# A change to a kernel

A Trainium2 kernel in Tile. Each change is traced through the code before it is run; then its result is given, and at the end why.

## The inputs

From the reference program:

~~~python
D_MODEL = 1024
BATCH = 1
SEQ = 256
DEPTH = 1
CHUNK = 64
N_META = 16
BLOCK = math.gcd(N_META, CHUNK)
N_MIXERS = 2
N_LAYERS_A = (DEPTH + N_MIXERS - 1) // N_MIXERS
N_LAYERS_B = DEPTH // N_MIXERS
EPS = 1e-6
D_FF = 2816
A_HEADS = 8
A_DK = D_MODEL // 2 // A_HEADS
A_DV = D_MODEL // A_HEADS
A_CONV = 4
A_QK = A_HEADS * A_DK
A_V = A_HEADS * A_DV
A_COLS = 2 * A_QK + 2 * A_V + 2 * A_HEADS
B_HEADS = 8
B_DK = 128
B_DV = D_MODEL // B_HEADS
B_F = B_HEADS * B_DK
B_I = B_HEADS * B_DV
B_COLS = 2 * B_F + 2 * B_I
DEPTH_2 = 2
N_A_LAYERS = DEPTH_2 // 2
N_B_LAYERS = DEPTH_2 - N_A_LAYERS
NEG_INF = -1e30
GDN_QK_HEADS = 8
GDN_V_HEADS = 16
GDN_HEAD_DIM = 128
GDN_QK_DIM = GDN_QK_HEADS * GDN_HEAD_DIM
GDN_V_DIM = GDN_V_HEADS * GDN_HEAD_DIM
GDN_CONV_DIM = 2 * GDN_QK_DIM + GDN_V_DIM
GDN_IN_DIM = GDN_CONV_DIM + GDN_V_DIM + 2 * GDN_V_HEADS
GDN_CONV_WIDTH = 4
GDN_CHUNK = 64
SWA_Q_HEADS = 16
SWA_KV_HEADS = 4
SWA_GROUP = SWA_Q_HEADS // SWA_KV_HEADS
SWA_WINDOW = 128
def setup_inputs(seed=0):
    out = dict(first_inputs(seed))
    for name, value in second_inputs(seed + 1).items():
        if name != "x":
            out[name + "_2"] = value
    return out
def setup_inputs(seed=0):
    import zlib
    import numpy as np
    out = dict(_drawn_inputs(seed))
    spreads = {}
    factors = {'a_conv_b': 3.451,
     'a_norm_w_2': 4.205,
     'a_out_norm_w_2': 6.774,
     'kv_norm_w_2': 8.0,
     'b_norm_w_2': 8.0,
     'b_sinks_2': 197.091,
     'ffn_norm_w_2': 4.184,
     'ffn_conv_b_2': 4.063,
     'final_norm_w_2': 22.533,
     'rel_bias_table_2': 3.201}
    for name, (base, spread) in spreads.items():
        noise = np.random.default_rng([zlib.crc32(name.encode()), seed]).standard_normal(out[name].shape)
        drawn = base * np.exp(spread * noise) if base else spread * noise
        out[name] = jnp.asarray(drawn.astype(out[name].dtype))
    for name, factor in factors.items():
        out[name] = (out[name] * factor).astype(out[name].dtype)
    return out
~~~

## The kernel

This version passes the check below. Parts that the changes do not touch are left out, as marked.

~~~python
import math
from contextlib import ExitStack, contextmanager
import numpy as np
import concourse.bass as bass
import concourse.tile as tile
from concourse import mybir
from concourse._compat import with_exitstack
F32 = mybir.dt.float32
F32R = mybir.dt.float32r
I32 = mybir.dt.int32
AF = mybir.ActivationFunctionType
ALU = mybir.AluOpType
AX = mybir.AxisListType
PSUM = bass.MemoryType.PSUM
DRAM = bass.MemoryType.DRAM
D = 1024
KD = 8
NM = 16
SEQ = 256
TT = NM + SEQ
KF = 22
EPS = 1e-6
NEG = -1e30
G_COL = 0
AC_W = 96
AC_B = AC_W + 32
GC_W = AC_B + 8
FC_W = GC_W + 128
FC_B = FC_W + 2 * 132
WO_C = FC_B + 88
NCOL = WO_C + 1
LOOK = 3
INVERT_COST = 55.0
GD_ORDER = [(kind, m) for kind, a, b in (("k", 0, 8), ("q", 0, 4), ("z", 0, 8), ("q", 4, 8), ("z", 8, 16), ("v", 0, 16))
            for m in range(a, b)]
K_ID = 0
K_TRI = 128
K_ML = 256
NKC = 512
class Weave:
    def __init__(self, pe, dve):
        self.pe, self.fill_dve = pe, dve
        self.now = self.dve = self.block = self.pool = 0.0
        self.done, self.fillers, self.chains, self.active, self.delayed = set(), [], [], [], []
        self.free = [0.0] * 8
    def mark(self, *name):
        self.done.add(name)
    def work(self, d, after=0.0):
        self.dve = max(self.dve, self.now + after) + d
        return self.dve
    def later(self, gen, t):
        self.delayed.append([t, gen])
    def gate(self, depth):
        while self.now < self.free[-depth]:
            yield self.free[-depth]
    def step(self):
# ... lines 57 to 71 left out
        return False
    def advance(self, c, pool):
        try:
            cost, lat, d = next(c[1])
            self.now += cost
            c[0] = (self.work(d) if d else self.now) + lat
        except StopIteration:
            pool.remove(c)
    def need(self, name):
        while name not in self.done:
            ready = [c for c in self.delayed if c[0] <= self.now]
            if ready:
                self.advance(ready[0], self.delayed)
            elif not self.step():
                self.now = min([c[0] for c in self.delayed] + [self.block])
    def run(self, conc):
        while self.chains or self.active or self.delayed or self.fillers:
            for c in list(self.chains):
                if len(self.active) < conc and all(d in self.done for d in c[0]):
                    self.active.append([self.now, c[1]])
                    self.chains.remove(c)
            pick = None
            for pool in (self.delayed, self.active):
                for c in pool:
                    if pick is None and c[0] <= self.now:
                        pick = (c, pool)
            if pick is not None:
                self.advance(*pick)
            elif not self.step():
                self.now = min([c[0] for c in self.delayed + self.active] + [self.block])
@with_exitstack
def stack_kernel(ctx, tc, w, xt, cols, rows, gw, baw, rel, kc, kb, out):
    nc = tc.nc
    V, S, P_, T_ = nc.vector, nc.scalar, nc.gpsimd, nc.tensor
    const = ctx.enter_context(tc.tile_pool(name="const", bufs=1))
    wraw = ctx.enter_context(tc.tile_pool(name="wraw", bufs=4))
    wspl = ctx.enter_context(tc.tile_pool(name="wspl", bufs=5))
    act_p = ctx.enter_context(tc.tile_pool(name="act", bufs=1))
    wk = ctx.enter_context(tc.tile_pool(name="wk", bufs=2))
    sm = ctx.enter_context(tc.tile_pool(name="sm", bufs=2))
    pp = ctx.enter_context(tc.tile_pool(name="pp", bufs=1, space=PSUM))
    rot = [0]
    def ps_mm(tag=None):
        if tag is None:
            rot[0] += 1
            tag = "st" if rot[0] % 3 == 0 else "mm"
        return pp.tile([128, 512], F32, name=tag, tag=tag, bufs=2 if tag == "st" else 4)
    def ps_ax():
        return pp.tile([128, 512], F32, name="ax", tag="ax", bufs=2)
    def after(first, then):
        tc.add_manual_dep(then.ins, first.ins.name,
                          mybir.DependencyInfo(mybir.DependencyClass.NoSync, mybir.DependencyReason.DATA),
                          reason="order")
    lastw, lastmm = [None], [None]
    state = {"next": 0, "half": {}, "extra": None, "end": 0}
    NH = 2 * w.shape[0]
    whole = {}
    def in_extra(u):
        return state["extra"] is not None and u < state["end"] and u % 8 in (1, 4, 7)
    def load_half(u, raw=None):
        if raw is None:
            raw = whole.get(u)
            if raw is None:
                raw = wraw.tile([128, 1024], F32, name="raw", tag="raw")
# ... lines 136 to 140 left out
        hi = pool.tile([128, 1024], F32R, name="whi", tag="whi")
        lo = pool.tile([128, 1024], F32R, name="wlo", tag="wlo")
# ... lines 143 to 149 left out
    def more_weights(first, tiles):
        with tc.tile_pool(name="wx", bufs=3) as pool:
            state["extra"], state["end"] = pool, (first + tiles) // 8
            yield
            state["extra"] = None
    def ahead(cur, want):
        while state["next"] < NH and state["next"] <= want:
            u = state["next"]
            extra = in_extra(u)
            live = [v for v in range(cur, u) if state["half"][v][2] is (state["extra"] if extra else wspl)]
            if u > cur and len(live) >= (3 if extra else 5):
                break
            load_half(u)
            state["next"] += 1
    def wtile(base, i):
        t = base + i
        hf = t // 8
        u = hf
        for _ in range(LOOK):
            u += 1
            while u in whole:
                u += 1
        ahead(hf, u)
        hi, lo, _ = state["half"][hf]
        c = (t % 8) * 128
        return hi[:, c:c + 128], None if lo is None else lo[:, c:c + 128]
    h = act_p.tile([128, KD, TT], F32, name="h")
    xh = act_p.tile([128, KD, TT], F32R, name="xh")
    xl = act_p.tile([128, KD, TT], F32R, name="xl")
    colt = const.tile([128, NCOL], F32, name="colt")
    kct = const.tile([128, NKC], F32, name="kct")
    rowt = const.tile([128, 64], F32, name="rowt")
    nc.sync.dma_start(out=colt[:, 0:96], in_=cols[:, 0:96])
    raw0 = wraw.tile([128, 1024], F32, name="raw", tag="raw")
# ... lines 184 to 188 left out
    for u in range(1, 4):
        raws.append(wraw.tile([128, 1024], F32, name="raw", tag="raw"))
# ... lines 191 to 193 left out
    ident = kct[:, K_ID:K_ID + 128]
    tri = kct[:, K_TRI:K_TRI + 128]
    ml_mask = kct[:, K_ML:K_ML + 256]
    ones = const.tile([128, 128], F32, name="ones")
    V.memset(ones, 1.0)
    epsc = const.tile([128, 2], F32, name="epsc")
    V.memset(epsc[:, 0:1], EPS)
    V.memset(epsc[:, 1:2], 4.0 * EPS)
    dm0 = const.tile([128, 1], F32, name="dm0")
    S.activation(out=dm0, in_=epsc[:, 0:1], func=AF.Silu)
# ... lines 204 to 206 left out
    def consts():
        nc.sync.dma_start(out=kct[:, 128:], in_=kc[:, 128:])
        nc.sync.dma_start(out=colt[:, 96:], in_=cols[:, 96:])
    def gcol(i, k):
        return colt[:, G_COL + i * 8 + k:G_COL + i * 8 + k + 1]
    def mm3(ps, wt, x, first, last):
        hi, lo = wt
        xhh, xll = x
        T_.matmul(ps, hi, xhh, start=first, stop=False)
        T_.matmul(ps, hi, xll, start=False, stop=False)
        lastmm[0] = T_.matmul(ps, lo, xhh, start=False, stop=last)
    def proj_m(base, m, kt, rhs, T, tag=None):
        ps = ps_mm(tag)[:, :T]
        for k in range(kt):
            mm3(ps, wtile(base, m * kt + k), rhs(k), k == 0, k == kt - 1)
        return ps
# ... lines 223 to 242 left out
    def rsqrt_dve(v, n, pool):
        y = pool.tile([128, n], F32, name="rq_y")
        t = pool.tile([128, n], F32, name="rq_t")
# ... lines 246 to 255 left out
    def warm(ps, n, dep=None):
        for _ in range(n):
            ins = T_.matmul(ps[:, 0:128], ones, ones, start=True, stop=True)
            if dep is not None:
                after(dep, ins)
    class Norm:
        def __init__(self, T, pe=False):
            self.T = T
            self.pe = [ps_ax(), ps_ax()] if pe else None
            self.acc = wk.tile([128, TT], F32, name="acc", tag="acc", bufs=2)
            self.n = 0
        def add(self, src, warm=True):
            a = self.acc[:, :self.T]
            if self.pe is not None:
                sq = wk.tile([128, TT], F32, name="sq", tag="sq", bufs=3)
# ... lines 271 to 277 left out
            else:
                sq = wk.tile([128, TT], F32, name="sq", tag="sq", bufs=3)
# ... lines 280 to 285 left out
            if self.n == 4 and warm:
                d = sm.tile([128, 1], F32, name="dmy", tag="dmy")
                S.activation(out=d, in_=a[:, 0:1], func=AF.Sqrt)
        def finish(self, half=False, act=True, fill=(0, 0)):
            T = self.T
# ... lines 291 to 294 left out
            sd = sm.tile([128, 3], F32, name="sd", tag="sd")
# ... lines 296 to 312 left out
            if act:
                S.activation(out=sd[:, :n], in_=sd[:, :n], func=AF.Sqrt)
                rt = sm.tile([128, 3], F32, name="rt", tag="rt", bufs=3)
# ... lines 316 to 325 left out
            rb = wk.tile([128, TT], F32, name="rb", tag="rb", bufs=2)
# ... lines 327 to 329 left out
    def prep(k, gi, t0):
        hk = h[:, k, t0:]
        S.activation(out=xh[:, k, t0:], in_=hk, func=AF.Identity, scale=gcol(gi, k))
        V.scalar_tensor_tensor(out=xl[:, k, t0:], in0=hk, scalar=gcol(gi, k),
                               in1=xh[:, k, t0:].bitcast(F32), op0=ALU.mult, op1=ALU.subtract)
    def prep_full(k, gi, t0, rb):
        hk = h[:, k, t0:]
        T = TT - t0
        xn = wk.tile([128, TT], F32, name="xn", tag="sq", bufs=3)
        V.scalar_tensor_tensor(out=xn[:, :T], in0=hk, scalar=gcol(gi, k), in1=rb[:, :T],
                               op0=ALU.mult, op1=ALU.mult)
        S.copy(xh[:, k, t0:], xn[:, :T])
        V.tensor_tensor(out=xl[:, k, t0:], in0=xn[:, :T], in1=xh[:, k, t0:].bitcast(F32), op=ALU.subtract)
    def rescale(gi, t0, rb):
        for k in range(KD):
            prep_full(k, gi, t0, rb)
    def xrhs(t0):
        return lambda k: (xh[:, k, t0:], xl[:, k, t0:])
    def split(dh, dl, src):
        S.copy(dh, src)
        V.tensor_tensor(out=dl, in0=src, in1=dh.bitcast(F32), op=ALU.subtract)
    def down(base, kt, rhs, T, t0, post, fin, group=0, pss=None):
        if post is None:
            def evac(m, ps):
                V.tensor_tensor(out=h[:, m, t0:], in0=ps, in1=h[:, m, t0:], op=ALU.add)
                fin(m)
# ... lines 356 to 359 left out
        with tc.tile_pool(name="yg", bufs=1) as yp:
            yg = yp.tile([128, KD, TT], F32, name="yg")
            def evac(m, ps):
                nrm.add(ps)
                S.activation(out=yg[:, m, :T], in_=ps, func=AF.Identity, scale=gcol(gi, m))
            proj(base, KD, kt, rhs, T, evac, group)
            _, rb = nrm.finish(half, fill=(3, 8))
            for m in range(KD):
                t = wk.tile([128, TT], F32, name="t1", tag="t1", bufs=2)
# ... lines 369 to 371 left out
    def ffn(base, T, t0, rb, conv, post, fin, group=4, gi=None):
        with tc.tile_pool(name="hid", bufs=1) as hp, more_weights(base, 66 * KD):
            hh = hp.tile([128, KF, T], F32R, name="hh")
            hl = hp.tile([128, KF, T], F32R, name="hl")
            pend = {}
            def evac(m, ps):
# ... lines 378 to 380 left out
                t = wk.tile([128, TT], F32, name="fu", tag=f"fu{m % 2}", bufs=3 - m % 2)[:, :T]
                if conv is None:
                    V.tensor_tensor(out=t, in0=ps, in1=rb[:, :T], op=ALU.mult)
                else:
                    c = j + KF * (m % 2)
                    wc = lambda tap: colt[:, FC_W + conv * 132 + tap * 44 + c:FC_W + conv * 132 + tap * 44 + c + 1]
                    if m < group:
                        zr = wk.tile([128, TT], F32, name="zr", tag="sq", bufs=3)[:, :T]
# ... lines 389 to 422 left out
    def fin(m):
        prep(m, 2, 0)
        if m == KD - 1:
            for k in range(KD):
                n1.add(h[:, k, :])
# ... lines 428 to 431 left out
    def lnsig(x, n, pool, dep=None):
        a = pool.tile([128, n], F32, name="lg_a")
        V.scalar_tensor_tensor(out=a, in0=x, scalar=-1.0, in1=x, op0=ALU.mult, op1=ALU.max)
        e = pool.tile([128, n], F32, name="lg_e")
# ... lines 436 to 440 left out
        y = pool.tile([128, n], F32, name="lg_y")
# ... lines 442 to 449 left out
    def fin(m):
        prep(m, 4, NM)
        if m == KD - 1:
            for k in range(KD):
                n2.add(h[:, k, NM:])
    with tc.tile_pool(name="ml", bufs=1) as mp, tc.tile_pool(name="mw", bufs=2) as mq, more_weights(base, 32 * KD):
        qk = mp.tile([128, 8, TT], F32, name="qk")
        va = mp.tile([128, 3, 8, 130], F32, name="va")
        hh = mp.tile([128, 8, SEQ], F32R, name="mhh")
        hl = mp.tile([128, 8, SEQ], F32R, name="mhl")
        P_.memset(va[:, :, :, 128:130], 1.0)
        gwt = mp.tile([128, KD, 16], F32, name="gwt")
        nc.gpsimd.dma_start(out=gwt, in_=gw)
        gwh = mp.tile([128, KD, 16], F32R, name="gwh")
        gwl = mp.tile([128, KD, 16], F32R, name="gwl")
        split(gwh, gwl, gwt)
        def ev_qk(m, ps):
            c = (4, 5, 6, 7, 0, 1, 2, 3)[m]
            zr = wk.tile([128, TT], F32, name="zr", tag="fu0", bufs=3)
            V.tensor_tensor(out=zr, in0=ps, in1=rb, op=ALU.mult)
            wc = lambda tap: colt[:, AC_W + tap * 8 + c:AC_W + tap * 8 + c + 1]
            y = wk.tile([128, TT], F32, name="cy", tag="fu1", bufs=2)
            S.activation(out=y, in_=zr, func=AF.Identity, scale=wc(3), bias=colt[:, AC_B + c:AC_B + c + 1])
            for d in (1, 2, 3):
                V.scalar_tensor_tensor(out=y[:, d:], in0=zr[:, :TT - d], scalar=wc(3 - d), in1=y[:, d:],
                                       op0=ALU.mult, op1=ALU.add)
            lastsilu[0] = S.activation(out=qk[:, c, :], in_=y, func=AF.Silu)
        def ev_v(m, ps):
            vr = wk.tile([128, TT], F32, name="vr", tag="fu0", bufs=3)
            V.tensor_tensor(out=vr, in0=ps, in1=rb, op=ALU.mult)
            pt = ps_ax()
            T_.transpose(pt[:, 0:128], vr[:, NM:NM + 128], ident)
            T_.transpose(pt[:, 128:256], vr[:, NM + 128:], ident)
            T_.transpose(pt[:16, 256:384], vr[:, 0:NM], ident)
            S.copy(va[:, 1:3, m, 0:128], pt[:, 0:256].rearrange("p (a b) -> p a b", a=2))
            S.copy(va[:16, 0, m, 0:128], pt[:16, 256:384])
        proj(base, 4, KD, xrhs(0), TT, ev_v, group=4)
        def vp(m):
            ev_v(m, proj_m(base, vpos[m], KD, xrhs(0), TT))
        def kqp(m):
            ev_qk(m, proj_m(base, kqpos[m], KD, xrhs(0), TT))
# ... lines 491 to 493 left out
        g_sb = mp.tile([128, 3, 16], F32, name="g_sb")
# ... lines 495 to 497 left out
        gr = mp.tile([16, TT], F32, name="gr")
# ... lines 499 to 501 left out
        pgt = ps_ax()
# ... lines 503 to 506 left out
        fx = mp.tile([128, 24], F32, name="fx")
        V.tensor_copy(fx.rearrange("p (a b) -> p a b", a=3), g_sb[:, :, 8:16])
        lg = lnsig(fx, 24, mp)
        lf = mp.tile([128, 3, 8], F32, name="lf")
# ... lines 511 to 522 left out
        F_ = mp.tile([128, 2, 8], F32, name="F_")
        V.tensor_copy(F_, psf[:, 8:24].rearrange("p (a b) -> p a b", a=2))
        G_ = mp.tile([128, 3, 8], F32, name="G_")
# ... lines 526 to 535 left out
        gt = mp.tile([8, TT], F32, name="gt")
        V.tensor_copy(gt, pst[:8, :TT])
        mt = mp.tile([8, TT], F32, name="mt")
# ... lines 539 to 544 left out
        M_ = mp.tile([128, 2, 8], F32, name="M_")
        V.tensor_copy(M_, psm[:, 0:16].rearrange("p (a b) -> p a b", a=2))
        wms, wxs, pns, ogs = {}, {}, {}, {}
        def exp_after(ins):
            after(lastsilu[0], ins)
        def sc(hd):
# ... lines 551 to 558 left out
            wx = mq.tile([128, 384], F32, name="wx", tag="wx", bufs=3)
# ... lines 560 to 564 left out
            wm = mq.tile([16, 256], F32, name="wm", tag="wm", bufs=3)
# ... lines 566 to 572 left out
        def num(hd):
# ... lines 574 to 581 left out
            dn = sm.tile([128, 2], F32, name="dn", tag="dn")
# ... lines 583 to 586 left out
            hb = mq.tile([128, 2, 128], F32, name="hb", tag="hb")
# ... lines 588 to 590 left out
        def fin_head(hd):
            hb = pns.pop(hd)
            pt = ps_ax()
            for i in range(2):
                T_.transpose(pt[:, i * 128:i * 128 + 128], hb[:, i, :], ident)
            y = mq.tile([128, 256], F32, name="my", tag="my")
            V.scalar_tensor_tensor(out=y, in0=ogs.pop(hd), scalar=1.0, in1=pt[:, 0:256], op0=ALU.add, op1=ALU.mult)
            split(hh[:, hd, :], hl[:, hd, :], y)
        def ogp(m):
            ps = proj_m(base, ogpos[m], KD, xrhs(NM), SEQ)
            t = wk.tile([128, TT], F32, name="ot", tag="fu0", bufs=3)
            V.tensor_tensor(out=t[:, :SEQ], in0=ps, in1=rb[:, NM:], op=ALU.mult)
            og = mq.tile([128, SEQ], F32, name="og", tag="og", bufs=6)
            S.activation(out=og, in_=t[:, :SEQ], func=AF.Tanh, scale=0.5)
            ogs[m] = og
# ... lines 606 to 608 left out
        em = mp.tile([128, 2, 8], F32, name="em")
        V.tensor_tensor(out=em, in0=F_, in1=M_, op=ALU.add)
        exp_after(S.activation(out=em, in_=em, func=AF.Exp, scale=-1.0))
# ... lines 612 to 627 left out
    gdr = ctx.enter_context(tc.tile_pool(name="gdr", bufs=1, space=DRAM))
    UG = 4 * 129 * 32
    ud = [gdr.tile([16, UG], F32, name=f"ud{i}") for i in range(2)]
    gcd = gdr.tile([16, 256], F32, name="gcd")
    xyd = [gdr.tile([64, 32, 64], F32, name=f"xyd{i}") for i in range(2)]
    n3 = []
    gv = ctx.enter_context(ExitStack())
    gvp = gv.enter_context(tc.tile_pool(name="gv", bufs=1))
    gx_ = gvp.tile([128, 4096], F32, name="gx", tag="Vn")
# ... lines 637 to 639 left out
    def fin(m):
        S.activation(out=xg[:, m, :], in_=h[:, m, NM:], func=AF.Identity, scale=gcol(6, m))
        if m == 0:
            n3.append(Norm(SEQ, True))
        n3[0].add(h[:, m, NM:])
# ... lines 645 to 648 left out
    with tc.tile_pool(name="gd", bufs=1) as gp, tc.tile_pool(name="gw", bufs=2) as gq:
        def unit():
            return gp.tile([128, SEQ], F32, name="u1k", tag="u1k", bufs=55)
        def unit_r():
            return gp.tile([128, SEQ], F32R, name="u1k", tag="u1k", bufs=55)
        Vn = gvp.tile([128, 2, 16, 128], F32, name="Vn", tag="Vn")
        bat = unit()
        nc.gpsimd.dma_start(out=bat, in_=baw.rearrange("p a b -> p (a b)"))
        pss = ps_mm("mm")
        qT, kT = {}, {}
        def conv4(c, ps, scaled=True):
            if not scaled:
                zr = wk.tile([128, TT], F32, name="zr", tag="sq", bufs=3)[:, :SEQ]
                V.tensor_tensor(out=zr, in0=ps, in1=rb[:, :SEQ], op=ALU.mult)
                ps = zr
            wc = lambda tap: colt[:, GC_W + tap * 32 + c:GC_W + tap * 32 + c + 1]
            y = wk.tile([128, TT], F32, name="gy", tag="fu0", bufs=3)[:, :SEQ]
            S.activation(out=y, in_=ps, func=AF.Copy, scale=wc(3))
            for d in (1, 2, 3):
                V.scalar_tensor_tensor(out=y[:, d:], in0=ps[:, :SEQ - d], scalar=wc(3 - d), in1=y[:, d:],
                                       op0=ALU.mult, op1=ALU.add)
            return y
        pos = {km: i for i, km in enumerate(GD_ORDER)}
        fill = Weave(pe=0.32, dve=0.14)
        nfill = [0]
        def ps_fill(late):
            if not late:
                return ps_mm()
            nfill[0] += 1
            return ps_mm("st") if nfill[0] % 3 else ps_ax()
        tanh0 = [None]
        def tanh_silu(dst, y):
            t = wk.tile([128, TT], F32, name="vs", tag="fu1", bufs=2)[:, :SEQ]
            tanh0[0] = S.activation(out=t, in_=y, func=AF.Tanh, scale=0.5)
            V.scalar_tensor_tensor(out=dst, in0=t, scalar=1.0, in1=y, op0=ALU.add, op1=ALU.mult)
        def ev_qk(m, ps):
            y = conv4((m + 8) % 16, ps, m >= 4)
            dst = unit()
            (kT if m < 8 else qT)[m % 8] = dst
            tanh_silu(dst, y)
            t = fill.work(1.2 if m >= 4 else 1.55)
            fill.free.append(t)
            fill.later(sumsq(m, dst), fill.work(0.34, t + 0.6 - fill.now) + 0.3)
        def sumsq(m, src):
            sq = wk.tile([128, TT], F32, name="sq", tag="sq", bufs=3)
            S.activation(out=sq[:, :SEQ], in_=src, func=AF.Square)
            yield 0.0, 1.0, 0.0
            for i in range(2):
                T_.matmul(pss[:, i * 16 + m:i * 16 + m + 1], sq[:, i * 128:i * 128 + 128], ones[:, 0:1],
                          start=True, stop=True)
            fill.mark("q", m)
            yield 0.43, 0.0, 0.0
        def qkp(m):
            late = ("g",) in fill.done
            yield from fill.gate(3)
            ps = ps_fill(late)[:, :SEQ]
            b0 = base + pos["kq"[m // 8], m % 8] * KD
            for k in range(KD):
                mm3(ps, wtile(b0, k), xrhs(NM)(k), k == 0, k == KD - 1)
                yield
            ev_qk(m, ps)
# ... lines 710 to 722 left out
        def vt(m, y):
            while ("n",) not in fill.done:
                yield 0.0, 0.5, 0.0
            pt = ps_ax()
            for i in range(2):
                T_.transpose(pt[:, i * 128:i * 128 + 128], y[:, i * 128:i * 128 + 128], ident)
            for i in range(2):
                S.activation(out=Vn[:, i, m, :], in_=pt[:, i * 128:i * 128 + 128], func=AF.Copy,
                             scale=nkh[:, i, m // 2:m // 2 + 1])
            fill.mark("v", m)
            yield 0.43, 0.0, 0.0
        bar = gp.tile([32, SEQ], F32, name="bar")
        bab = gp.tile([128, 2, 32], F32, name="bab")
# ... lines 736 to 748 left out
        def gates():
            yield 0.0, 0.8, 0.0
            pbt = ps_ax()
            for i in range(2):
                T_.transpose(pbt[:, i * 32:i * 32 + 32], bar[:, i * 128:i * 128 + 128], ident[:32, :32])
            V.tensor_copy(bab, pbt[:, 0:64].rearrange("p (a b) -> p a b", a=2))
            yield 0.2, 0.3, 0.2
            fill.mark("b")
        ssk = gp.tile([128, 2, 8], F32, name="ssk")
        nq2 = gp.tile([128, 2, 8], F32, name="nq2")
        nk = gp.tile([128, 2, 8], F32, name="nk")
        nkh = gp.tile([128, 2, 8], F32, name="nkh")
        rk2 = gp.tile([128, 2, 8], F32, name="rk2")
        ax_ = gp.tile([128, 2, 16], F32, name="ax_")
        ea = gp.tile([128, 16], F32, name="ea")
        gg = gp.tile([128, 2, 16], F32, name="gg")
        bt = gp.tile([128, 2, 16], F32, name="bt")
        cc = gp.tile([128, 2, 16], F32, name="cc")
        cn = gp.tile([128, 2, 16], F32, name="cn")
        gc = gp.tile([128, 2, 16], F32, name="gc")
        gx = gp.tile([128, 16], F32, name="gx")
        def norms():
            psv = pss[:, 0:32].rearrange("p (a b) -> p a b", a=2)
            V.tensor_scalar(out=ssk, in0=psv[:, :, 0:8], scalar1=4.0 * EPS, scalar2=None, op0=ALU.add)
            sskf = ssk.rearrange("p a b -> p (a b)")
            rk = rsqrt_dve(sskf, 16, gp)
            V.tensor_tensor(out=nk.rearrange("p a b -> p (a b)"), in0=sskf, in1=rk, op=ALU.mult)
            V.tensor_scalar(out=nkh, in0=nk, scalar1=0.5, scalar2=None, op0=ALU.mult)
            V.reciprocal(rk2.rearrange("p a b -> p (a b)"), sskf)
            fill.mark("n")
            yield 0.0, 0.0, 2.4
        def norms_q():
            psv = pss[:, 0:32].rearrange("p (a b) -> p a b", a=2)
            V.tensor_scalar(out=nq2, in0=psv[:, :, 8:16], scalar1=4.0 * EPS, scalar2=4.0 * 128.0 * EPS,
                            op0=ALU.add, op1=ALU.mult)
            yield 0.0, 0.0, 0.1
            fill.mark("nq")
        gct = gp.tile([16, SEQ], F32, name="gct")
        gcb = {}
        def gload(vh):
            if vh < 16:
                gcb[vh] = unit()
                nc.sync.dma_start(out=gcb[vh], in_=bass.AP(tensor=gcd.tensor, offset=gcd.offset + 256 * vh,
                                                           ap=[[0, 128], [1, 256]]))
        def gates2():
            V.tensor_tensor(out=ax_, in0=bab[:, :, 16:32],
                            in1=rowt[:, 16:32].unsqueeze(1).to_broadcast([128, 2, 16]), op=ALU.add)
            axf = ax_.rearrange("p a b -> p (a b)")
            lg = lnsig(axf, 32, gp)
            V.tensor_scalar(out=axf, in0=axf, scalar1=0.0, scalar2=None, op0=ALU.max)
            V.scalar_tensor_tensor(out=axf, in0=lg, scalar=2.0, in1=axf, op0=ALU.mult, op1=ALU.add)
            after(tanh0[0], S.activation(out=ea, in_=rowt[:, 32:48], func=AF.Exp))
            V.scalar_tensor_tensor(out=gg, in0=ax_, scalar=-1.0, in1=ea.unsqueeze(1).to_broadcast([128, 2, 16]),
                                   op0=ALU.mult, op1=ALU.mult)
            S.activation(out=bt, in_=bab[:, :, 0:16], func=AF.Exp, scale=-1.0)
            btf = bt.rearrange("p a b -> p (a b)")
            V.tensor_scalar(out=btf, in0=btf, scalar1=1.0, scalar2=None, op0=ALU.add)
            V.reciprocal(btf, btf)
            for i in range(2):
                V.tensor_tensor(out=cc[:, i, :].rearrange("p (a b) -> p a b", b=2),
                                in0=bt[:, i, :].rearrange("p (a b) -> p a b", b=2),
                                in1=rk2[:, i, :].unsqueeze(2).to_broadcast([128, 8, 2]), op=ALU.mult)
            V.tensor_scalar(out=cn, in0=cc, scalar1=-1.0, scalar2=None, op0=ALU.mult)
            yield 0.0, 1.5, 3.6
            pgc = ps_ax()
            for i in range(2):
                T_.matmul(pgc[:, i * 16:i * 16 + 16], tri, gg[:, i, :], start=True, stop=True)
            T_.matmul(pgc[:, 32:48], ones, gg[:, 0, :], start=True, stop=True)
            V.tensor_copy(gc, pgc[:, 0:32].rearrange("p (a b) -> p a b", a=2))
            V.tensor_tensor(out=gx, in0=pgc[:, 32:48], in1=gc[:, 0, :], op=ALU.subtract)
            yield 0.3, 0.3, 0.2
            pgt = ps_ax()
            for i in range(2):
                T_.transpose(pgt[:16, i * 128:i * 128 + 128], gc[:, i, :], ident)
            S.copy(gct, pgt[:16, 0:256])
            nc.sync.dma_start(out=gcd, in_=gct)
            yield 0.43, 2.5, 0.0
            gload(0)
            gload(1)
            gload(2)
            yield 0.0, 2.5, 0.0
            fill.mark("g")
        N21, A, zs, hhs, hls = {}, {}, {}, {}, {}
        def urows(g):
            t = ud[g // 16]
            return bass.AP(tensor=t.tensor, offset=t.offset + (g % 16) * UG, ap=[[128, 128], [UG, 2], [1, 128]])
        def zp(m):
            yield from fill.gate(3)
# ... lines 837 to 841 left out
            t = wk.tile([128, TT], F32, name="zt", tag="fu1", bufs=2)[:, :SEQ]
            S.activation(out=t, in_=ps, func=AF.Tanh, scale=0.5)
            z = unit()
            V.scalar_tensor_tensor(out=z, in0=t, scalar=1.0, in1=ps, op0=ALU.add, op1=ALU.mult)
            zs[m] = z
            fill.free.append(fill.work(0.34, 0.7))
            fill.mark("z", m)
        def stage1(q8):
            kt, qt = kT.pop(q8), qT.pop(q8)
            pk = ps_mm("mm")
            T_.matmul(pk[:, 0:256], kt[:, 0:128], kt, start=True, stop=True)
            T_.matmul(pk[:, 256:384], kt[:, 128:256], kt[:, 128:256], start=True, stop=True)
            pq = ps_mm("mm")
            T_.matmul(pq[:, 0:256], kt[:, 0:128], qt, start=True, stop=True)
            T_.matmul(pq[:, 256:384], kt[:, 128:256], qt[:, 128:256], start=True, stop=True)
            pqm = gq.tile([128, 2, 128], F32, name="pqm", tag="pqm", bufs=1)
            V.tensor_tensor(out=pqm, in0=pq[:, 0:384].rearrange("p (a b) -> p a b", a=3)[:, 0:3:2, :],
                            in1=tri.unsqueeze(1).to_broadcast([128, 2, 128]), op=ALU.mult)
            U, A[q8], N21[q8] = [unit(), unit()], [unit(), unit(), unit()], unit()
            for j in range(2):
                vh = 2 * q8 + j
                pg = gcb.pop(vh)
                dc = gq.tile([128, 384], F32, name="dc", tag="dc", bufs=2)
                for i in range(2):
                    S.activation(out=dc[:, i * 256:i * 256 + 128], in_=pg[:, i * 128:i * 128 + 128], func=AF.Relu,
                                 scale=-1.0, bias=gc[:, i, vh:vh + 1])
                S.activation(out=dc[:, 128:256], in_=pg[:, 128:256], func=AF.Exp, bias=gx[:, vh:vh + 1])
                dv = dc.rearrange("p (a b) -> p a b", a=3)[:, 0:3:2, :]
                S.activation(out=dv, in_=dv, func=AF.Exp, scale=-1.0)
                for i in range(2):
                    V.scalar_tensor_tensor(out=U[j][:, i * 128:i * 128 + 128], in0=pk[:, i * 256:i * 256 + 128],
                                           scalar=cn[:, i, vh:vh + 1], in1=dc[:, i * 256:i * 256 + 128],
                                           op0=ALU.mult, op1=ALU.mult)
                nc.sync.dma_start(out=urows(4 * q8 + 2 * j), in_=U[j])
                V.tensor_tensor(out=N21[q8][:, j * 128:j * 128 + 128], in0=pk[:, 128:256], in1=dc[:, 128:256],
                                op=ALU.mult)
                V.tensor_tensor(out=A[q8][2][:, j * 128:j * 128 + 128], in0=pq[:, 128:256], in1=dc[:, 128:256],
                                op=ALU.mult)
                V.tensor_tensor(out=A[q8][j].rearrange("p (a b) -> p a b", a=2), in0=pqm, in1=dv, op=ALU.mult)
                gload(vh + 3)
                fill.work(1.9)
                yield 0.64, 0.3, 0.0
        def front(hf):
            for q8 in range(4 * hf, 4 * hf + 4):
                while ("q", 8 + q8) not in fill.done:
                    yield 0.0, 0.5, 0.0
                yield from stage1(q8)
            fill.mark("s", hf)
        B = gp.tile([128, 32, 32], F32, name="B", tag="B")
        Z = gp.tile([128, 32, 32, 2], F32, name="Z", tag="Z")
        P_.memset(Z, 0.0)
        P_.memset(Z.rearrange("p a b t -> p (a b t)")[:, 0:2048:66], 1.0)
        tmp = gp.tile([128, 256], F32, name="tmp")
        lastinv = [None]
        xyt = [gp.tile([128, 4, 256], F32, name=f"XY{i}") for i in range(3)]
        for t in xyt:
            P_.memset(t, 0.0)
        def invert(hf):
            p0 = 64 * hf
            pr = slice(p0, p0 + 64)
            X, Y = Z[pr, :, :, 0], Z[pr, :, :, 1]
            nc.sync.dma_start(out=B[pr], in_=bass.AP(tensor=ud[hf].tensor, offset=ud[hf].offset,
                                                     ap=[[129 * 32, 64], [128, 32], [1, 32]]))
            first = None
            for i in range(31):
                n = 31 - i
                t = tmp[pr, 0:n * (i + 1)].rearrange("p (r j) -> p r j", r=n)
                ins = P_.tensor_tensor(out=t, in0=X[:, i, 0:i + 1].unsqueeze(1).to_broadcast([64, n, i + 1]),
                                 in1=B[pr, i, i + 1:32].unsqueeze(2).to_broadcast([64, n, i + 1]), op=ALU.mult)
                if first is None and lastinv[0] is not None:
                    after(lastinv[0], ins)
                first = ins
                P_.tensor_tensor(out=X[:, i + 1:32, 0:i + 1], in0=X[:, i + 1:32, 0:i + 1], in1=t, op=ALU.add)
            lastinv[0] = P_.tensor_copy(Y, X.rearrange("p i j -> p j i"))
            nc.gpsimd.dma_start(out=xyd[hf], in_=Z[pr].rearrange("p a b t -> p a (b t)"))
            fill.pool = max(fill.pool, fill.dve + 3.0) + INVERT_COST
            yield 0.0, fill.pool + 4.0 - fill.now, 0.0
            fill.mark("i", hf)
        def levels(q8):
            u = [unit(), unit()]
            for j in range(2):
                nc.sync.dma_start(out=u[j], in_=urows(4 * q8 + 2 * j))
            if q8 < 6:
                XY = xyt[q8 % 3]
            elif q8 == 6:
                XY = gp.tile([128, 4, 256], F32, name="XY", tag="B")
                P_.memset(XY, 0.0)
            else:
                XY = gp.tile([128, 2048], F32, name="XY", tag="Z")[:, 0:1024].rearrange("p (g c) -> p g c", g=4)
                P_.memset(XY, 0.0)
            src = xyd[q8 // 4]
            for a in range(4):
                ins = nc.sync.dma_start(out=XY[32 * a:32 * a + 32, :, 64 * a:64 * a + 64], in_=bass.AP(
                    tensor=src.tensor, offset=src.offset + (16 * (q8 % 4) + a) * 2048,
                    ap=[[64, 32], [4 * 2048, 4], [1, 64]]))
                after(lastw[0], ins)
            xyv = XY.rearrange("p g (c t) -> p g c t", t=2)
            X, Y = xyv[:, :, :, 0], xyv[:, :, :, 1]
            yield 0.0, 3.0, 0.0
            def us(g, r0, nr, c0, ncl):
                return u[g // 2][r0:r0 + nr, (g % 2) * 128 + c0:(g % 2) * 128 + c0 + ncl]
            r32 = unit()[:, 0:128].rearrange("p (g n) -> p g n", g=4)
            pr = ps_mm("mm")
            for b in (0, 64):
                for g in range(4):
                    ins = T_.matmul(pr[b + 32:b + 64, g * 32:g * 32 + 32], us(g, b, 32, b + 32, 32), X[b:b + 32, g, b:b + 32],
                                    start=True, stop=True)
                    if b == 0 and g == 0:
                        after(lastmm[0], ins)
            for b in (32, 96):
                S.copy(r32[b:b + 32], pr[b:b + 32, 0:128].rearrange("p (g n) -> p g n", g=4))
            yield 0.5, 0.9, 0.0
            px = ps_mm("mm")
            for b in (0, 64):
                for g in range(4):
                    T_.matmul(px[b:b + 32, g * 32:g * 32 + 32], r32[b + 32:b + 64, g, :],
                              Y[b + 32:b + 64, g, b + 32:b + 64], start=True, stop=True)
                for g in range(4):
                    T_.matmul(px[b + 32:b + 64, g * 32:g * 32 + 32], Y[b + 32:b + 64, g, b + 32:b + 64],
                              r32[b + 32:b + 64, g, :], start=True, stop=True)
            for b in (0, 64):
                V.tensor_copy(Y[b:b + 32, :, b + 32:b + 64], px[b:b + 32, 0:128].rearrange("p (g n) -> p g n", g=4))
                V.tensor_copy(X[b + 32:b + 64, :, b:b + 32],
                              px[b + 32:b + 64, 0:128].rearrange("p (g n) -> p g n", g=4))
            yield 1.0, 0.4, 0.8
            r64 = unit().rearrange("p (g n) -> p g n", g=4)
            pr = ps_mm("mm")
            for g in range(4):
                T_.matmul(pr[64:128, g * 64:g * 64 + 64], us(g, 0, 64, 64, 64), X[0:64, g, 0:64], start=True, stop=True)
            S.copy(r64[64:128], pr[64:128, 0:256].rearrange("p (g n) -> p g n", g=4))
            yield 0.43, 0.7, 0.0
            px = ps_mm("mm")
            for g in range(4):
                T_.matmul(px[0:64, g * 64:g * 64 + 64], r64[64:128, g, :], Y[64:128, g, 64:128], start=True, stop=True)
            V.tensor_copy(Y[0:64, :, 64:128], px[0:64, 0:256].rearrange("p (g n) -> p g n", g=4))
            yield 0.43, 0.4, 0.3
            yield from solve(q8, Y)
# ... lines 979 to 1006 left out
        def outp(q8, pc):
            aa = A.pop(q8)
            po = ps_mm("mm")
            ss = sm.tile([128, 4], F32, name="ss", tag="ss")
# ... lines 1011 to 1021 left out
            rv = sm.tile([128, 4], F32, name="rv", tag="rv")
# ... lines 1023 to 1033 left out
            for j in range(2):
                vh = 2 * q8 + j
                fill.need(("z", vh))
                y = gq.tile([128, 256], F32, name="gyo", tag="gyo", bufs=1)
                V.scalar_tensor_tensor(out=y, in0=pt[:, j * 256:j * 256 + 256], scalar=colt[:, WO_C:WO_C + 1],
                                       in1=zs.pop(vh), op0=ALU.mult, op1=ALU.mult)
                hhs[vh], hls[vh] = unit_r(), unit_r()
                split(hhs[vh], hls[vh], y)
            yield 0.85, 0.8, 1.5
            fill.mark("h", q8)
        base_o = base + 48 * KD
        def op_all():
            while any(("v", m) not in fill.done for m in range(16)):
                yield ("v",)
            acc = [ps_mm("st"), ps_mm("st"), ps_ax(), ps_ax()]
            pss = [acc[j // 2][:, (j % 2) * SEQ:(j % 2) * SEQ + SEQ] for j in range(KD)]
            for k in range(16):
                while ("h", k // 2) not in fill.done:
                    yield ("h", k // 2)
                for j in range(KD):
                    mm3(pss[j], wtile(base_o, KD * k + j), (hhs[k], hls[k]), k == 0 and j % 2 == 0, k == 15 and j % 2 == 1)
                    yield
            for j in range(KD):
                ev_o(j, pss[j])
        def ev_o(m, ps):
            V.tensor_tensor(out=h[:, m, NM:], in0=ps, in1=h[:, m, NM:], op=ALU.add)
            prep(m, 9, NM)
            n4.add(h[:, m, NM:])
        first()
        gen = {"k": qkp, "q": lambda m: qkp(8 + m), "v": vp, "z": zp}
        fill.fillers = [gen[kind](m) for kind, m in GD_ORDER[4:]] + [op_all()]
        fill.chains = [([("q", 4)], gates()), ([("q", m) for m in range(8)], norms()),
                       ([("q", m) for m in range(8, 16)], norms_q()), ([("n",), ("b",)], gates2()),
                       ([("g",)], front(0)), ([("s", 0)], invert(0)), ([("s", 0)], front(1)),
                       ([("s", 1), ("i", 0)], invert(1))]
        for q8 in range(8):
# ... lines 1070 to 1078 left out
    def fin(m):
        prep(m, 7, NM)
        n5.add(h[:, m, NM:])
    bctx = ctx.enter_context(ExitStack())
    bp = bctx.enter_context(tc.tile_pool(name="bias", bufs=1))
    relt = bp.tile([32, 16], F32, name="relt")
    kbt = bp.tile([33, 384], F32, name="kbt")
    msk = bp.tile([16, 384], F32, name="msk")
    bv = bp.tile([16, 384], F32, name="bv")
    Tb = bp.tile([128, 16, 256], F32, name="Tb")
    bvd = gdr.tile([16, 16, 384], F32, name="bvd")
    def bias_in():
        nc.gpsimd.dma_start(out=relt, in_=rel)
        nc.gpsimd.dma_start(out=kbt, in_=kb)
        nc.gpsimd.dma_start(out=msk, in_=bass.AP(tensor=kb.tensor, offset=kb.offset + 32 * 384, ap=[[0, 16], [1, 384]]))
    def bias_rows():
        pb = ps_ax()
        T_.matmul(pb[:16, 0:384], relt, kbt[:32, :], start=True, stop=True)
        V.tensor_tensor(out=bv, in0=pb[:16, 0:384], in1=msk, op=ALU.add)
        nc.gpsimd.dma_start(out=bvd.rearrange("q h x -> h q x"), in_=bv.unsqueeze(1).to_broadcast([16, 16, 384]))
    pace = bp.tile([128, 8], F32, name="pace")
    def bias_tile(a):
        P_.tensor_copy(pace[:, a:a + 1], newest[0].bitcast(F32))
        nc.gpsimd.dma_start(out=Tb[16 * a:16 * a + 16], in_=bass.AP(
            tensor=bvd.tensor, offset=bvd.offset + 127 - 16 * a, ap=[[16 * 384 - 1, 16], [384, 16], [1, 256]]))
# ... lines 1104 to 1106 left out
    ffn(base, SEQ, NM, rb, 0, None, fin, gi=9)
# ... lines 1108 to 1110 left out
    def fin(m):
        prep(m, 10, NM)
        n6.add(h[:, m, NM:])
    with more_weights(base, 20 * KD), tc.tile_pool(name="at", bufs=1) as ap_, tc.tile_pool(name="aw", bufs=2) as aq:
        kk = ap_.tile([128, 2, SEQ], F32, name="kk")
        vt = ap_.tile([128, 2, 256], F32, name="vt")
        hh = ap_.tile([128, 8, SEQ], F32R, name="ahh")
        hl = ap_.tile([128, 8, SEQ], F32R, name="ahl")
        def ev_kv(m, ps):
            if m < 2:
                V.tensor_tensor(out=kk[:, m, :], in0=ps, in1=rb[:, :SEQ], op=ALU.mult)
            else:
                t = wk.tile([128, TT], F32, name="vtt", tag="fu0", bufs=3)[:, :SEQ]
                S.copy(t, ps)
                pt = ps_ax()
                for i in range(2):
                    T_.transpose(pt[:, i * 128:i * 128 + 128], t[:, i * 128:i * 128 + 128], ident)
                for i in range(2):
                    S.activation(out=vt[:, i, (m - 2) * 128:(m - 2) * 128 + 128], in_=pt[:, i * 128:i * 128 + 128],
                                 func=AF.Copy, scale=rt[:, i:i + 1])
        proj(base, 4, KD, xrhs(NM), SEQ, ev_kv, group=4)
# ... lines 1132 to 1135 left out
        def qp(m):
            ps = proj_m(base, m, KD, xrhs(NM), SEQ)
            qt = aq.tile([128, SEQ], F32, name="qt", tag="qt", bufs=3)
            V.tensor_tensor(out=qt, in0=ps, in1=rb[:, :SEQ], op=ALU.mult)
            qts[m] = qt
        def hq_of(m, hf):
            return (m if m < 4 else m + 4) + 4 * hf
        def sco(m):
            qt = qts.pop(m)
            h0 = hq_of(m, 0)
            mx = sm.tile([128, 2, 2], F32, name="mx", tag="mx")
            ss = []
            for hf in range(2):
# ... lines 1149 to 1155 left out
                s = aq.tile([128, 384], F32, name="s", tag="s", bufs=4)
# ... lines 1157 to 1163 left out
            nm = sm.tile([128, 2, 2], F32, name="nm", tag="nm")
            dn = sm.tile([128, 2, 2], F32, name="adn", tag="adn", bufs=3)
            es = sm.tile([128, 2, 2], F32, name="es", tag="es")
# ... lines 1167 to 1180 left out
        def pv(m):
            ss, dn = pts.pop(m)
            pTs = []
            for hf in range(2):
# ... lines 1185 to 1187 left out
                pT = aq.tile([128, 384], F32, name="pT", tag="pT", bufs=3)
# ... lines 1189 to 1200 left out
            on = aq.tile([128, 256], F32, name="on", tag="on", bufs=2)
# ... lines 1202 to 1232 left out
    with tc.tile_pool(name="fo", bufs=1) as fp:
        o = [fp.tile([128, 2, SEQ], F32, name=f"o{k}") for k in range(KD // 2)]
# ... lines 1235 to 1239 left out
def _tiles(wm, order, group=0):
    k, m = wm.shape
    t = wm.reshape(k // 128, 128, m // 128, 128).transpose(2, 0, 1, 3)[order]
    return np.concatenate([t[:group].transpose(1, 0, 2, 3).reshape(-1, 128, 128), t[group:].reshape(-1, 128, 128)])
def _buckets():
    n = np.arange(128)
    nf = np.maximum(n, 1).astype(np.float32)
    large = 16 + (np.log(nf / np.float32(16)) / np.float32(math.log(8.0)) * np.float32(16)).astype(np.int32)
    return np.where(n < 16, n, np.minimum(large, 31))
# ... lines 1249 to 1303 left out
def kernel(**inputs):
# ... lines 1305 to 1309 left out
    for n, a in arrs.items():
        arrays[f"in_{n}"] = a
        args[n] = nc.dram_tensor(f"in_{n}", a.shape, mybir.dt.from_np(a.dtype), kind="ExternalInput").ap()
    out = nc.dram_tensor("out_t", (128, 8, SEQ), F32, kind="ExternalOutput").ap()
# ... lines 1314 to 1320 left out
~~~

## The check

Each version is built for the chip and then run in the instruction-level simulator with its race detector on. The run must end, and the outputs must be finite and agree with the reference within bounds. A version can fail by a data race, a semaphore race, a deadlock, NaN or inf, wrong values, a read of memory that it has not written, or a refusal by the build. The simulator fills memory that was never written with NaN and refuses most reads of bytes that still belong to an earlier tile. Tile gives a tile its slot at its first write; tiles of one tag take their slots in the order in which the code first writes them, while other ready work may be reordered; a deadlock over slots is found when the kernel is built.

## Change 1, to the kernel above

~~~diff
--- before.py
+++ after.py
@@ -104,7 +104,7 @@
     nc = tc.nc
     V, S, P_, T_ = nc.vector, nc.scalar, nc.gpsimd, nc.tensor
     const = ctx.enter_context(tc.tile_pool(name="const", bufs=1))
-    wraw = ctx.enter_context(tc.tile_pool(name="wraw", bufs=4))
+    wraw = ctx.enter_context(tc.tile_pool(name="wraw", bufs=5))
     wspl = ctx.enter_context(tc.tile_pool(name="wspl", bufs=5))
     act_p = ctx.enter_context(tc.tile_pool(name="act", bufs=1))
     wk = ctx.enter_context(tc.tile_pool(name="wk", bufs=2))
@@ -628,7 +628,6 @@
     gdr = ctx.enter_context(tc.tile_pool(name="gdr", bufs=1, space=DRAM))
     UG = 4 * 129 * 32
     ud = [gdr.tile([16, UG], F32, name=f"ud{i}") for i in range(2)]
-    gcd = gdr.tile([16, 256], F32, name="gcd")
     xyd = [gdr.tile([64, 32, 64], F32, name=f"xyd{i}") for i in range(2)]
     n3 = []
     gv = ctx.enter_context(ExitStack())
@@ -648,9 +647,9 @@
     n4 = Norm(SEQ)
     with tc.tile_pool(name="gd", bufs=1) as gp, tc.tile_pool(name="gw", bufs=2) as gq:
         def unit():
-            return gp.tile([128, SEQ], F32, name="u1k", tag="u1k", bufs=55)
+            return gp.tile([128, SEQ], F32, name="u1k", tag="u1k", bufs=52)
         def unit_r():
-            return gp.tile([128, SEQ], F32R, name="u1k", tag="u1k", bufs=55)
+            return gp.tile([128, SEQ], F32R, name="u1k", tag="u1k", bufs=52)
         Vn = gvp.tile([128, 2, 16, 128], F32, name="Vn", tag="Vn")
         bat = unit()
         nc.gpsimd.dma_start(out=bat, in_=baw.rearrange("p a b -> p (a b)"))
@@ -783,13 +782,6 @@
                             op0=ALU.add, op1=ALU.mult)
             yield 0.0, 0.0, 0.1
             fill.mark("nq")
-        gct = gp.tile([16, SEQ], F32, name="gct")
-        gcb = {}
-        def gload(vh):
-            if vh < 16:
-                gcb[vh] = unit()
-                nc.sync.dma_start(out=gcb[vh], in_=bass.AP(tensor=gcd.tensor, offset=gcd.offset + 256 * vh,
-                                                           ap=[[0, 128], [1, 256]]))
         def gates2():
             V.tensor_tensor(out=ax_, in0=bab[:, :, 16:32],
                             in1=rowt[:, 16:32].unsqueeze(1).to_broadcast([128, 2, 16]), op=ALU.add)
@@ -817,16 +809,6 @@
             V.tensor_copy(gc, pgc[:, 0:32].rearrange("p (a b) -> p a b", a=2))
             V.tensor_tensor(out=gx, in0=pgc[:, 32:48], in1=gc[:, 0, :], op=ALU.subtract)
             yield 0.3, 0.3, 0.2
-            pgt = ps_ax()
-            for i in range(2):
-                T_.transpose(pgt[:16, i * 128:i * 128 + 128], gc[:, i, :], ident)
-            S.copy(gct, pgt[:16, 0:256])
-            nc.sync.dma_start(out=gcd, in_=gct)
-            yield 0.43, 2.5, 0.0
-            gload(0)
-            gload(1)
-            gload(2)
-            yield 0.0, 2.5, 0.0
             fill.mark("g")
         N21, A, zs, hhs, hls = {}, {}, {}, {}, {}
         def urows(g):
@@ -858,9 +840,12 @@
             V.tensor_tensor(out=pqm, in0=pq[:, 0:384].rearrange("p (a b) -> p a b", a=3)[:, 0:3:2, :],
                             in1=tri.unsqueeze(1).to_broadcast([128, 2, 128]), op=ALU.mult)
             U, A[q8], N21[q8] = [unit(), unit()], [unit(), unit(), unit()], unit()
+            pgs = ps_mm("mm")
             for j in range(2):
                 vh = 2 * q8 + j
-                pg = gcb.pop(vh)
+                pg = pgs[:, j * 256:j * 256 + 256]
+                for i in range(2):
+                    T_.transpose(pg[:, i * 128:i * 128 + 128], gc[:, i, vh:vh + 1].to_broadcast([128, 128]), ident)
                 dc = gq.tile([128, 384], F32, name="dc", tag="dc", bufs=2)
                 for i in range(2):
                     S.activation(out=dc[:, i * 256:i * 256 + 128], in_=pg[:, i * 128:i * 128 + 128], func=AF.Relu,
@@ -872,21 +857,28 @@
                     V.scalar_tensor_tensor(out=U[j][:, i * 128:i * 128 + 128], in0=pk[:, i * 256:i * 256 + 128],
                                            scalar=cn[:, i, vh:vh + 1], in1=dc[:, i * 256:i * 256 + 128],
                                            op0=ALU.mult, op1=ALU.mult)
-                nc.sync.dma_start(out=urows(4 * q8 + 2 * j), in_=U[j])
+                t = fill.work(0.8)
+                fill.later(ustore(q8, j, U[j]), t + 0.5)
                 V.tensor_tensor(out=N21[q8][:, j * 128:j * 128 + 128], in0=pk[:, 128:256], in1=dc[:, 128:256],
                                 op=ALU.mult)
                 V.tensor_tensor(out=A[q8][2][:, j * 128:j * 128 + 128], in0=pq[:, 128:256], in1=dc[:, 128:256],
                                 op=ALU.mult)
                 V.tensor_tensor(out=A[q8][j].rearrange("p (a b) -> p a b", a=2), in0=pqm, in1=dv, op=ALU.mult)
-                gload(vh + 3)
-                fill.work(1.9)
-                yield 0.64, 0.3, 0.0
+                fill.work(1.1)
+                yield 0.86, 0.3, 0.0
+        stored = [0]
+        def ustore(q8, j, u):
+            (nc.gpsimd if q8 < 4 else nc.scalar).dma_start(out=urows(4 * q8 + 2 * j), in_=u)
+            stored[0] += 1
+            if stored[0] % 8 == 0:
+                fill.mark("s", stored[0] // 8 - 1)
+            yield 0.0, 0.0, 0.0
         def front(hf):
             for q8 in range(4 * hf, 4 * hf + 4):
                 while ("q", 8 + q8) not in fill.done:
                     yield 0.0, 0.5, 0.0
                 yield from stage1(q8)
-            fill.mark("s", hf)
+            fill.mark("f", hf)
         B = gp.tile([128, 32, 32], F32, name="B", tag="B")
         Z = gp.tile([128, 32, 32, 2], F32, name="Z", tag="Z")
         P_.memset(Z, 0.0)
@@ -900,7 +892,7 @@
             p0 = 64 * hf
             pr = slice(p0, p0 + 64)
             X, Y = Z[pr, :, :, 0], Z[pr, :, :, 1]
-            nc.sync.dma_start(out=B[pr], in_=bass.AP(tensor=ud[hf].tensor, offset=ud[hf].offset,
+            nc.gpsimd.dma_start(out=B[pr], in_=bass.AP(tensor=ud[hf].tensor, offset=ud[hf].offset,
                                                      ap=[[129 * 32, 64], [128, 32], [1, 32]]))
             first = None
             for i in range(31):
@@ -914,13 +906,17 @@
                 P_.tensor_tensor(out=X[:, i + 1:32, 0:i + 1], in0=X[:, i + 1:32, 0:i + 1], in1=t, op=ALU.add)
             lastinv[0] = P_.tensor_copy(Y, X.rearrange("p i j -> p j i"))
             nc.gpsimd.dma_start(out=xyd[hf], in_=Z[pr].rearrange("p a b t -> p a (b t)"))
-            fill.pool = max(fill.pool, fill.dve + 3.0) + INVERT_COST
-            yield 0.0, fill.pool + 4.0 - fill.now, 0.0
+            fill.pool = max(fill.pool, fill.now + 6.0) + INVERT_COST
+            yield 0.0, fill.pool + 6.0 - fill.now, 0.0
             fill.mark("i", hf)
+        turn = [0.0]
         def levels(q8):
             u = [unit(), unit()]
             for j in range(2):
                 nc.sync.dma_start(out=u[j], in_=urows(4 * q8 + 2 * j))
+            t = max(fill.now, turn[0])
+            turn[0] = t + 5.0
+            yield 0.0, t - fill.now, 0.0
             if q8 < 6:
                 XY = xyt[q8 % 3]
             elif q8 == 6:
@@ -1064,8 +1060,8 @@
         fill.fillers = [gen[kind](m) for kind, m in GD_ORDER[4:]] + [op_all()]
         fill.chains = [([("q", 4)], gates()), ([("q", m) for m in range(8)], norms()),
                        ([("q", m) for m in range(8, 16)], norms_q()), ([("n",), ("b",)], gates2()),
-                       ([("g",)], front(0)), ([("s", 0)], invert(0)), ([("s", 0)], front(1)),
-                       ([("s", 1), ("i", 0)], invert(1))]
+                       ([("g",)], front(0)), ([("s", 0)], invert(0)), ([("f", 0)], front(1)),
+                       ([("s", 1), ("s", 0)], invert(1))]
         for q8 in range(8):
             cond = [("i", q8 // 4)]
             if 3 <= q8 < 6:
~~~

### Trace

1. The hunks, in order.
   - `wraw` goes from `bufs=4` to 5. Its [128,1024] F32 tiles are 4096 bytes per partition.
   - The DRAM tile `gcd` goes.
   - Tag `u1k` goes from 55 to 52 slots of 1024 bytes.
   - `gct`, `gcb` and `gload` go, and so does the end of `gates2`: two transposes, a copy, a DMA and three loads.
   - `stage1` takes a third "mm" PSUM tile, `pgs`, filled by transposes of a broadcast column of `gc`.
   - The U stores move to `ustore`, delayed, on gpsimd for `q8 < 4` and on scalar otherwise. `"s"` is now marked there, and `front` marks `"f"`.
   - `invert` loads B on gpsimd, with a new time estimate.
   - `levels` gains a `turn` stagger after the `u` loads.
   - `front(1)` waits on `("f", 0)`; `invert(1)` waits on `("s", 1), ("s", 0)`.

2. Space in bytes. `wraw` adds 4096. `u1k` gives back 3 × 1024 = 3072, and `gct` [16,256] F32 gives back 1024. The net inside the gd phase is 0. Other phases carry the full 4096. Per partition, gd holds about 52 KiB of units, 16 of `Vn`, 4 of B, 8 of Z, 12 of `xyt` and some small tiles, above 92 KiB. The third ffn holds 2 × 22 × 256 × 4 = 45056 bytes of hidden tiles, 24 KiB of `wx` and about 21 KiB of the bias pool, near 90 KiB. The mixer holds 8.5 + 12.2 + 16 + 24 KiB and about 20 more. None of the printed phases exceeds gd, which does not grow.

3. Does the fifth raw buffer alter correctness? The printed start writes `raw0` and then `for u in range(1,4)`, four tiles. One more slot removes waits and adds none. The body of `load_half` is not shown.

4. Does the transpose produce what `gcb` held? The old path put row `vh` of `gct`, which is gc transposed, on all partitions: pg[p, i*128+n] = gc[n, i, vh]. The new operand is `gc[:, i, vh:vh+1].to_broadcast([128, 128])`, [128,128] with a free step of 0, and partitions still come from dim 0. The Trainium skill gives a TensorE transpose as in.T @ identity, so out[p, n] = gc[n, i, vh] for every p. For i = 0, 1 and vh = 0, 7, 15 the indices stay inside [128, 2, 16]. `gc` is written by `V.tensor_copy(gc, ...)` before `fill.mark("g")`, and `front(0)` requires `("g",)`.

5. Is `pgs` legal? Width 512 F32 is 2048 bytes, one bank. j=0 uses columns 0:256 and j=1 uses 256:512. Nothing accumulates there, so a cleared written-bit harms nothing. ScalarE reads `pg` from PSUM in the Relu and Exp. PE writing j=1 while ScalarE reads j=0 is a same-bank pair in one tile, and Tile orders that pair.

6. Can the "mm" slots (4) deadlock? `pss` is one and lives until `norms_q`, which needs q 8..15. `stage1` holds `pk`, `pq` and `pgs`, so four are used. A filler begun before "g" may hold a fifth through `if not late: return ps_mm()`. It was first written before `pk`, and its remaining matmuls and evacuation need nothing from `stage1`, so `pgs` waits and then proceeds. Later q fillers use `ps_mm("st") if nfill[0] % 3 else ps_ax()`. `sumsq` writes only `pss`. No cycle appears; `zp`'s PSUM lines are partly left out.

7. Who writes `ud` before `invert` reads it? Each `ustore` traces its DMA before `stored[0] += 1`. The delay times come from `fill.work`, which never decreases, so the stores leave the list in order. The eighth store (q8=3, j=1) marks ("s",0) and the sixteenth marks ("s",1). `invert(0)` needs ("s",0) and `invert(1)` needs both. The B load is therefore traced after its eight stores and Tile sees the DRAM RAW dependency, although scalar or gpsimd issues the store and gpsimd the load. The skill says that a shared queue does not order DMAs; the completion wait does.

8. The removed blocks and their waits: the `gcd` write-to-read wait goes with both its ends, and no `gcb` reader remains. `ax_`, `gx` and `cn` are still written before "g".

9. Does an early `invert(1)` collide with `invert(0)`? They use `pr` 0:64 and 64:128 of B, Z and tmp, and separate `xyd` tiles. `after(lastinv[0], ins)` still orders the multiplies, since `invert(0)` stands earlier in the chain list and its condition is met no later. B's and Z's reuse at q8 = 6, 7 comes through tags "B" and "Z". `levels(4..7)` needs ("i", 1), marked after `invert(1)` has traced its accesses.

10. Are 52 unit slots enough? During `stage1`, the three `gcb` loads are gone, which matches 55 − 3. U now lives until its store, which `fill.later` delays to `t + 0.5` or later in modelled time.
    The harder place is `levels`. Before the first `outp`, if all z and all stages are done, `zs` holds 16 and A with N21 holds 8 × 4 = 32, so 48. One level adds `u` (2), `r32` and `r64`: at most 52, since `u` is traced before `turn`.

11. Two levels together before any `outp`? They hold 48 + 4 = 52 after the `u` loads. The first `r32` would then be a 53rd, and nothing already held is freed until `r32` has its slot. That would be a build deadlock. It happens only if `run(conc)` admits two levels before the first `outp`, alongside `invert(1)`, which is listed ahead of them and is active for about 55 more modelled microseconds. With `conc` 2, `invert(1)` plus one level gives 52 at most, apart from units that `solve` might take. After ("i", 1), levels 0 to 3 have probably released many slots. The value of `conc`, the extra conditions and the body of `solve` are left out. The old count at that point contained no `gcb`, so the cut here is real and not offset.

12. The `turn` arithmetic: level 0 gets t = now, and a second started at that time gets t = now + 5, giving a non-negative latency. XY is written after the yield; the conditions for q8 3..5 are partly left out. This affects trace order only, and Tile derives the waits from that order.

13. New queue neighbours: Pool receives eight stores before `invert(0)`'s B load, then its long arithmetic. Later U stores go to scalar, so they do not queue behind that arithmetic. ScalarE's stores wait on VectorE writes to U, which do not depend on them.

14. Weighing: values, space, PSUM slots and DRAM order all close. The riskiest new access is the B load after the moved U stores, closed by `stored[0] % 8 == 0` marking "s" only after eight traced stores. The remaining risk is D through the 52 units in step 11. It depends on an unseen concurrency and is not established by the printed lines. The forecast is a pass.

Verdict before the run: it passes the check (chance of passing: 62 in 100).

### Result

The version deadlocked.

~~~text
DeadlockException: Deadlock detected!
Tile u1k_8921 (needed by I-8923, InstDMACopy from kernel.py::916) is waiting for a slot of tag 'u1k' (without tag= or offset=, a tile's tag is its name) of pool 'gd' (bufs=52); all of that tag's slots are held by u1k_7426, u1k_7472, u1k_7512, u1k_7535, u1k_7536, u1k_7537, u1k_7538, u1k_7580, u1k_7581, u1k_7582, u1k_7583, u1k_7626, u1k_7627, u1k_7628, u1k_7629, u1k_7672, u1k_7673, u1k_7674, u1k_7675, u1k_7707, u1k_7744, u1k_7782, u1k_7885, u1k_7921, u1k_8042, u1k_8043, u1k_8044, u1k_8045, u1k_8118, u1k_8119, u1k_8120, u1k_8121, u1k_8219, u1k_8220, u1k_8221, u1k_8222, u1k_8254, u1k_8290, u1k_833 [cut]
Tile whi_9958 (needed by I-9960, InstTensorCopy from kernel.py::144) is waiting for a slot of tag 'whi' (without tag= or offset=, a tile's tag is its name) of pool 'wspl' (bufs=5); all of that tag's slots are held by whi_9614, whi_9667, whi_9719, whi_9822, whi_9873.
Tile raw_10533 (needed by I-10534, InstDMACopy from kernel.py::136) is waiting for a slot of tag 'raw' (without tag= or offset=, a tile's tag is its name) of pool 'wraw' (bufs=5); all of that tag's slots are held by raw_10050, raw_10262, raw_10366, raw_10449, raw_9956.
If the tiles on a line above must be live at the same time, raise bufs= for their tag or give some of them another tag.
  line 1310, in kernel: with tile.TileContext(nc) as tc:
~~~

## Trying a fix

Steps 10 and 11 found it: `u1k_8921`, needed at line 916 by a `u` load in `levels`, finds all 52 `u1k` slots held (list cut). The fault is the cut to `bufs=52`; its slots paid for `wraw`'s fifth buffer, so that buffer must return the space.

~~~diff
--- before.py
+++ after.py
@@ -105,5 +105,5 @@
     V, S, P_, T_ = nc.vector, nc.scalar, nc.gpsimd, nc.tensor
     const = ctx.enter_context(tc.tile_pool(name="const", bufs=1))
-    wraw = ctx.enter_context(tc.tile_pool(name="wraw", bufs=5))
+    wraw = ctx.enter_context(tc.tile_pool(name="wraw", bufs=4))
     wspl = ctx.enter_context(tc.tile_pool(name="wspl", bufs=5))
     act_p = ctx.enter_context(tc.tile_pool(name="act", bufs=1))
@@ -648,7 +648,7 @@
     with tc.tile_pool(name="gd", bufs=1) as gp, tc.tile_pool(name="gw", bufs=2) as gq:
         def unit():
-            return gp.tile([128, SEQ], F32, name="u1k", tag="u1k", bufs=52)
+            return gp.tile([128, SEQ], F32, name="u1k", tag="u1k", bufs=56)
         def unit_r():
-            return gp.tile([128, SEQ], F32R, name="u1k", tag="u1k", bufs=52)
+            return gp.tile([128, SEQ], F32R, name="u1k", tag="u1k", bufs=56)
         Vn = gvp.tile([128, 2, 16, 128], F32, name="Vn", tag="Vn")
         bat = unit()
~~~

Four more units cost 4096 bytes, exactly what the fifth raw buffer returns, so the space total equals that of the passing kernel. Beyond the 48 units of `zs`, `A` and `N21`, eight stay free for levels, one more than before the change. The transposes and moved stores remain. The risk is that the new order of levels asks for more than eight, since `solve` and the concurrency are left out. A pass is the likelier outcome. Chance of passing: 74 in 100.

The patched version passed the check.

The run confirms that 56 `u1k` slots with four raw buffers pass; it was not run on a chip. The patch cures the fault for the check and keeps the transposes and moved stores, but gives up the fifth raw buffer. "that buffer must return the space" is unproven: no run tried more units beside `bufs=5`. Loading `u` after the `turn` wait is another, untested place to mend.

## Why change 1 failed

A tile takes its slot at its first write, in code order within a tag, as the check states. A level's later `r32` and `r64` tiles therefore queue behind another level's waiting `u`, while the `outp` that frees `zs` and `A` comes only after them. Before the change the tag had 55 slots at this peak; `gload`'s prefetch, whose slots the cut took, is over by then. The `turn` wait also changed the order of the levels.

On a chip. The build stops while the instructions are being ordered, so no program exists and nothing reaches a chip.

The trace in hindsight. Step 11 found the place but closed it with "With `conc` 2, `invert(1)` plus one level gives 52 at most". The value 2 was assumed without evidence. The printed code pointed elsewhere: `xyt` has three buffers, chosen by `XY = xyt[q8 % 3]`, so three levels are likely meant to overlap. Their `u` pairs would bring the 48 units to 54, which exceeds 52 and fits the patched version's 56.

It also supposed that levels 0 to 3 had probably released slots. The held list, cut as it is, shows seven runs of four adjacent names, from `u1k_7535` to `u1k_7538` on, which fit the three `A` units and the `N21` unit of seven stages, so the early stages had released none of these. The stagger stands after the `u` loads and delays none of them.

Step 10's "which matches 55 − 3" speaks of `stage1` only: `gload` ends at `vh` 15, before the peak. Step 11 said so and then dropped it. Step 10's "at most 52, since `u` is traced before `turn`" counts one level only and leaves out what `solve` may take. It does not bound the tag's peak, because the yields after the `u` loads let later levels claim `u` before an earlier level's `r32`. Step 14 named the 52 units as the remaining risk; its forecast of a pass was what failed. Steps 4 and 7, on the values and the DRAM order, hold.

To carry over. When a change cuts a shared tag's `bufs` by the number of tiles it removes, recount the live tiles at the tag's own peak, including every overlapping generator that claims units before it waits. Tiles removed elsewhere in time give that peak nothing.
